# A change to a kernel

A Trainium2 kernel in Tile. Each change is traced through the code before it is run; then its result is given, and at the end why.

## The inputs

From the reference program:

~~~python
D_MODEL = 1024
BATCH = 1
SEQ = 256
DEPTH = 2
D_MIX = D_MODEL
FOX_HEADS = 8
FOX_HEAD_DIM = 64
FOX_WIDTH = FOX_HEADS * FOX_HEAD_DIM
Q_BLOCK = 128
S5_WIDTH = D_MIX - FOX_WIDTH
S5_GROUP = 16
S5_GROUPS = S5_WIDTH // S5_GROUP
S5_STATE = 64
EVEN_IN = 3 * FOX_WIDTH + FOX_HEADS + S5_WIDTH
MLSTM_HEADS = 8
MLSTM_HEAD_DIM = D_MIX // MLSTM_HEADS
MLSTM_CHUNK = 64
CONV_WIDTH = 4
ODD_IN = 4 * D_MIX + 2 * MLSTM_HEADS
N_GROUPS = 4
EXPERTS_PER_GROUP = 4
N_EXPERTS = N_GROUPS * EXPERTS_PER_GROUP
EXPERT_TOP_K = 2
D_EXPERT = 256
DN_ALPHA = (2 * DEPTH) ** 0.25
DN_BETA = (8 * DEPTH) ** -0.25
N_EVEN = (DEPTH + 1) // 2
N_ODD = DEPTH // 2
LN_EPS = 1e-5
DEPTH_2 = 1
A_HEADS = 8
A_HEAD_DIM = 128
IDX_HEADS = 8
IDX_DIM = 64
TOPK_MAX = 256
REL_BUCKETS = 32
REL_MAX_DIST = 128
B_HEADS = 8
B_HEAD_DIM = D_MODEL // B_HEADS
B_CHUNK = 64
C_HEADS = 4
C_QK_DIM = 256
C_V_DIM = 512
C_CHUNK = 128
EXPERTS_PER_GROUP_2 = 8
N_EXPERTS_2 = N_GROUPS * EXPERTS_PER_GROUP_2
EPS = 1e-6
def setup_inputs(seed=0):
    out = dict(first_inputs(seed))
    for name, value in second_inputs(seed + 1).items():
        if name != "x":
            out[name + "_2"] = value
    return out
def setup_inputs(seed=0):
    import zlib
    import numpy as np
    out = dict(_drawn_inputs(seed))
    spreads = {}
    factors = {'s5_a_re': 64.0,
     's5_a_im': 42.584,
     's5_log_dt': 39.256,
     's5_b_re': 37.808,
     's5_b_im': 46.528,
     's5_c_re': 48.616,
     's5_c_im': 36.528,
     's5_b_glu': 8.0,
     'mlstm_conv_b': 8.0,
     'mlstm_i_bias': 8.0,
     'moe_b_group': 5.889,
     'moe_b_expert': 7.767,
     'rel_bias_2': 2.746,
     'norm2_g_2': 3.362,
     'hgrn_norm_g_2': 8.0,
     'router_group_b_2': 8.0,
     'router_expert_b_2': 8.0}
    for name, (base, spread) in spreads.items():
        noise = np.random.default_rng([zlib.crc32(name.encode()), seed]).standard_normal(out[name].shape)
        drawn = base * np.exp(spread * noise) if base else spread * noise
        out[name] = jnp.asarray(drawn.astype(out[name].dtype))
    for name, factor in factors.items():
        out[name] = (out[name] * factor).astype(out[name].dtype)
    return out
~~~

## The kernel

This version passes the check below. Parts that the changes do not touch are left out, as marked.

~~~python
import math
from contextlib import ExitStack, contextmanager
import numpy as np
import concourse.bass as bass
import concourse.tile as tile
from concourse import mybir
F32 = mybir.dt.float32
F32R = mybir.dt.float32r
BF16 = mybir.dt.bfloat16
I32 = mybir.dt.int32
U16 = mybir.dt.uint16
AF = mybir.ActivationFunctionType
ALU = mybir.AluOpType
AX = mybir.AxisListType
PSUM = bass.MemoryType.PSUM
# ... lines 16 to 24 left out
C_ID, C_CM, C_CMT, C_US, C_M16, C_DESC, C_IOTA, C_SEL, C_REV, C_OC, C_SLOT, C_OH8, C_END = (
# ... lines 26 to 28 left out
VEC_AT = {n: sum(w for _, w in VEC[:i]) for i, (n, _) in enumerate(VEC)}
# ... lines 30 to 32 left out
def constants():
# ... lines 34 to 39 left out
    c[:, C_M16] = (p // 16) % 2 == 0
    c[:, C_M16 + 1] = (p // 16) % 2 == 1
# ... lines 42 to 51 left out
    for i, m in enumerate((64, 32, 16, 8, 4, 2, 1)):
# ... lines 53 to 72 left out
    return {"cst": c, "lvl": lv, "rot": rot, "dec": dec.astype(np.float32), "boh": oh}
# ... lines 74 to 78 left out
def feat(v):
    return np.ascontiguousarray(v.reshape(-1, 128).T)
# ... lines 81 to 90 left out
def prepare(a):
# ... lines 92 to 94 left out
    o["ew"] = np.concatenate([tiles_of(w[:, 1544:2056]), tiles_of(w[:, :1536])], 0)
# ... lines 96 to 103 left out
    def rs(t):
        return t.reshape(16, 128).T
# ... lines 106 to 114 left out
    v["cw"] = np.concatenate([a["mlstm_conv_w"][0].T.reshape(16, 128, 4).transpose(1, 0, 2),
# ... lines 116 to 143 left out
    for name, width in (("aq", 1024), ("ak", 1024), ("av", 1024), ("iq", 512), ("ik", 64), ("iw", 8), ("bq", 1024),
                        ("bf", 1024), ("bi", 1024), ("bg", 1024), ("cq", 1024), ("ck", 1024), ("cv", 2048),
# ... lines 146 to 163 left out
WI_UNITS = (("iq", 0), ("aq", 0), ("ak", 0), ("av", 0), ("aq", 1), ("ak", 1), ("av", 1),
            ("bf", 0), ("bq", 0), ("ga", 0), ("ga", 1), ("bi", 0), ("bg", 0), ("bf", 1), ("bq", 1), ("bi", 1), ("bg", 1),
            ("cq", 0), ("ck", 0), ("gb", 0), ("gb", 1), ("cv", 0), ("cg", 0), ("cv", 1), ("cg", 1),
            ("cq", 1), ("ck", 1), ("gc", 0), ("gc", 1), ("cv", 2), ("cg", 2), ("cv", 3), ("cg", 3))
WI_AT = {u: i for i, u in enumerate(WI_UNITS)}
class Stop(Exception):
    pass
class Net:
# ... lines 172 to 181 left out
    def phase(self, name, **banks):
        assert sum(banks.values()) <= 8
        with self.tc.tile_pool(name=name, bufs=1, reuse_waits="tile") as p, \
                self.tc.tile_pool(name=name + "_late", bufs=1, reuse_waits="tile") as self.late, \
                self.tc.tile_pool(name=name + "_ps", bufs=1, space=PSUM, reuse_waits="tile") as pp:
# ... lines 187 to 189 left out
    def wider_ring(self, l, n, m):
        base = self.rings
        with self.tc.tile_pool(name=f"ring{l}", bufs=n, reuse_waits="tile") as r, \
                self.tc.tile_pool(name=f"ring{l}b", bufs=m, reuse_waits="tile") as r2:
# ... lines 194 to 197 left out
    def ps(self, tag):
        b = self.pp.tile([128, 512], F32, name=tag, tag=tag, bufs=self.banks[tag])
        return b
# ... lines 201 to 203 left out
    def weights(self, src):
# ... lines 205 to 207 left out
        shape = src.shape
# ... lines 209 to 216 left out
        self.nc.sync.dma_start(v, src)
        return v
    def pieces(self, name, i, n=2):
        return [self.A[name][n * i + j] for j in range(n)]
# ... lines 221 to 223 left out
    def split_now(self, w):
# ... lines 225 to 228 left out
        if self.marks is not None:
            m = self.mp.tile([128, 1], F32, name="mark")
            self.nc.gpsimd.tensor_copy(m, lo[:, 0, :1].bitcast(F32))
            self.marks.append(m)
        return hi, lo
    def halves(self, hi, lo, v):
        self.nc.scalar.activation(hi, v, AF.Copy)
        self.nc.vector.tensor_tensor(lo, v, hi.bitcast(F32), op=ALU.subtract)
# ... lines 237 to 241 left out
    def dense_feat(self, hT, srcs, evac):
        c = 0
        q = None
        for src in srcs:
            w = self.weights(src)
            nk, n = w.shape[1], w.shape[2]
            step = min(n, 1024 // nk)
            for s0 in range(0, n, step):
                hi, lo = self.split(w[:, :, s0:s0 + step])
                for j in range(step // 128):
                    if q is None:
                        q = self.ps("z").rearrange("p (c t) -> p c t", c=2)
                    s = slice(128 * j, 128 * j + 128)
                    for k in range(nk):
                        self.mm3(q[:, c % 2, :], (hi[:, k, s], lo[:, k, s]), (hT[0][:, k, :], hT[1][:, k, :]), k == 0, k == nk - 1)
                    c += 1
                    if c % 2 == 0:
                        evac(c - 2, q)
                        q = None
        if q is not None:
            evac(c - 1, q)
    def dense_tok(self, hT, srcs, evac):
        q = [self.ps("z"), self.ps("z")]
        for c, src in enumerate(srcs):
            w = self.weights(src)
            cs = slice(256 * c, 256 * c + 256)
            for k0 in range(0, 8, 4):
                hi, lo = self.split(w[:, k0:k0 + 4, :])
                for b in range(2):
                    s = slice(128 * b, 128 * b + 128)
# ... lines 272 to 276 left out
    def dense_out(self, parts, name, evac):
        q = [[self.ps("z"), self.ps("z")], [self.ps("z"), self.ps("a")]]
        for h in range(2):
            hT = parts[h]
            for c in range(2):
                w = self.weights(self.A[name][2 * h + c])
                u = [self.split(w[:, k0:k0 + 2, :]) for k0 in (0, 2)]
                for k0, b in ((0, 0), (0, 1), (2, 0), (2, 1)) if not (h and c) else ((0, 0), (2, 0), (0, 1), (2, 1)):
                    s = slice(128 * b, 128 * b + 128)
# ... lines 286 to 292 left out
    def transposed(self, src, put, tag):
        nc = self.nc
        for k in range(0, 8, 2):
            q = self.ps(tag)
            v = q.rearrange("p (k t) -> p k t", k=2)
            for j in range(2):
                for b in range(2):
                    nc.tensor.transpose(v[:, j, b * 128:(b + 1) * 128], src[:, b, (k + j) * 128:(k + j + 1) * 128], self.ident)
            put(k, v)
    def copy_to(self, dst):
        nc = self.nc
        def put(k, v):
            if k % 4:
                nc.vector.tensor_copy(dst[:, k:k + 2, :], v)
            else:
                nc.scalar.activation(dst[:, k:k + 2, :], v, AF.Copy)
# ... lines 309 to 312 left out
    def halves_to(self, dst):
        return lambda k, v: self.halves(dst[0][:, k:k + 2, :], dst[1][:, k:k + 2, :], v)
    def powm(self, out, in_, scale, eps):
        nc = self.nc
        t = self.sm.tile([128, 1], F32, name="pw")
        nc.vector.tensor_scalar(t, in_, scale, eps, op0=ALU.mult, op1=ALU.add)
        nc.gpsimd.tensor_tensor(out, t, self.mhalf, op=ALU.pow)
    def normalise(self, x, out=None, rows=()):
# ... lines 321 to 325 left out
        for n in range(2):
# ... lines 327 to 331 left out
            if rows:
                nc.vector.scalar_tensor_tensor(o[:, n], x[:, n], m, rows[0][:, 0], op0=ALU.subtract, op1=ALU.mult)
                nc.vector.scalar_tensor_tensor(o[:, n], o[:, n], r, rows[0][:, 1], op0=ALU.mult, op1=ALU.add)
            else:
                nc.vector.tensor_scalar(o[:, n], x[:, n], m, r, op0=ALU.subtract, op1=ALU.mult)
    def row_pair(self, t, i):
        src = self.A["lnr"]
        self.nc.gpsimd.dma_start(t, bass.AP(tensor=src.tensor, offset=src.offset + 2048 * i, ap=[[0, 128], [1024, 2], [1, 1024]]))
# ... lines 340 to 347 left out
    def gained(self, p, gT, bT, put):
        nc = self.nc
        def f(k, v):
            t = self.w2(p, [2, 256], "gt")
            nc.scalar.activation(t[:, 0], v[:, 0], AF.Identity, scale=gT[:, k:k + 1], bias=bT[:, k:k + 1])
# ... lines 353 to 355 left out
    def gained_to(self, dst, gT, bT):
        def f(k, v):
            for j in range(2):
                self.nc.scalar.activation(dst[:, k + j], v[:, j], AF.Identity, scale=gT[:, k + j:k + j + 1], bias=bT[:, k + j:k + j + 1])
# ... lines 360 to 375 left out
    def run(self):
        tc, nc, A = self.tc, self.nc, self.A
        with ExitStack() as es:
# ... lines 379 to 392 left out
            cst = cp.tile([128, C_END], F32, name="cst")
            self.vec = cp.tile([128, V_END], F32, name="vec")
            nc.scalar.dma_start(cst[:, :128], A["cst"][:, :128])
            for n in range(2):
                nc.sync.dma_start(x[:, n], A["x"][n])
            self.cst = cst
            self.ident = cst[:, C_ID:C_ID + 128]
# ... lines 400 to 403 left out
            self.oh128 = cst[:, C_OH8:C_OH8 + 1024].rearrange("p (h q) -> p h q", h=8)
            self.oh = cst[:36, C_OH8:C_OH8 + 1024].rearrange("p (h q) -> p h q", h=8)
# ... lines 406 to 412 left out
            try:
                self.mixer0(x)
                self.moe(0, x)
                with tc.tile_pool(name="extra", bufs=3, reuse_waits="tile") as r:
# ... lines 417 to 424 left out
        at = VEC_AT[name]
        return self.vec[:n, at:at + dict(VEC)[name]]
    def consts(self):
        nc, A, cst = self.nc, self.A, self.cst
        nc.sync.dma_start(self.vec, A["vec"])
        nc.sync.dma_start(cst[:, 128:], A["cst"][:, 128:])
        for i, c in enumerate((C_ID, C_CM, C_CMT, C_US)):
            nc.gpsimd.tensor_copy(self.cb[:, i], cst[:, c:c + 128])
        nc.gpsimd.memset(self.cb[:, 4], 1.0)
    def ones_column(self, r, m):
        return self.cst[:, C_OC + 36 - r:C_OC + 36 - r + m]
    def modulation_start(self):
# ... lines 437 to 439 left out
        nc.scalar.activation(e, ct, AF.Exp, scale=-1.0)
# ... lines 441 to 443 left out
    def modulation(self, p, js, every, bufs, after):
        nc, A, ct = self.nc, self.A, self.v("ct")
        def bits():
            for j in js:
# ... lines 448 to 462 left out
                m = slice(4 * j, 4 * j + 4)
# ... lines 464 to 474 left out
    def rows(self, vec, tag):
        nc = self.nc
        out = []
        for n in range(2):
            q = self.ps(tag)
            for c in range(4):
                d = self.sm.tile([128, 128], F32, name="diag")
                nc.scalar.activation(d, self.ident, AF.Identity, scale=vec[:, 4 * n + c:4 * n + c + 1])
                nc.tensor.matmul(q[:, 128 * c:128 * c + 128], self.ones[:, :128], d, start=True, stop=True)
            out.append(q)
        return out
    def toeplitz_rows(self, p):
# ... lines 487 to 489 left out
        oh = self.w2(p, [512], "oh")
# ... lines 491 to 493 left out
        r = self.w2(p, [512], "r")
        nc.vector.tensor_copy(r[:8], q[:8, :])
        nc.gpsimd.dma_start(self.rr, r[:8])
    def s5_lambda(self, T, ar, ai, ld):
        nc = self.nc
        dt, e, th, r, g, lre, lim = T
        n = lre
        nc.scalar.activation(dt, ld, AF.Exp)
        nc.vector.tensor_mul(e, ar, dt)
        nc.scalar.activation(e, e, AF.Exp)
        nc.vector.tensor_mul(th, ai, dt)
        nc.vector.tensor_scalar(n, th, 1.0 / TWO_PI, MAGIC, op0=ALU.mult, op1=ALU.add)
        nc.vector.tensor_scalar(n, n, MAGIC, None, op0=ALU.subtract)
        nc.vector.scalar_tensor_tensor(r, n, -RPC1, th, op0=ALU.mult, op1=ALU.add)
        nc.vector.scalar_tensor_tensor(r, n, -RPC2, r, op0=ALU.mult, op1=ALU.add)
        nc.vector.scalar_tensor_tensor(r, n, -RPC3, r, op0=ALU.mult, op1=ALU.add)
        nc.vector.tensor_scalar(g, r, math.pi / 2, -TWO_PI, op0=ALU.is_gt, op1=ALU.mult)
        nc.vector.scalar_tensor_tensor(g, r, math.pi / 2, g, op0=ALU.add, op1=ALU.add)
        nc.vector.tensor_scalar(r, r, PI_LO, -PI_LO, op0=ALU.min, op1=ALU.max)
        nc.vector.tensor_scalar(g, g, PI_LO, -PI_LO, op0=ALU.min, op1=ALU.max)
    def s5_lambda2(self, T):
        nc = self.nc
        dt, e, th, r, g, lre, lim = T
        nc.scalar.activation(lim, r, AF.Sin)
        nc.scalar.activation(lre, g, AF.Sin)
        nc.vector.tensor_mul(lre, lre, e)
        nc.vector.tensor_mul(lim, lim, e)
    def cmul(self, eng, re, im, t, ar, ai, br, bi, neg_im=False):
        eng.tensor_tensor(re, ar, br, op=ALU.mult)
        eng.tensor_tensor(t, ai, bi, op=ALU.mult)
        eng.tensor_tensor(re, re, t, op=ALU.subtract)
        eng.tensor_tensor(im, ar, bi, op=ALU.mult)
        eng.tensor_tensor(t, ai, br, op=ALU.mult)
        if neg_im:
            eng.tensor_scalar(im, im, -1.0, None, op0=ALU.mult)
            eng.tensor_tensor(im, im, t, op=ALU.subtract)
        else:
            eng.tensor_tensor(im, im, t, op=ALU.add)
# ... lines 532 to 589 stand in the diff
        for g in range(2):
            h = slice(64 * g, 64 * g + 64)
            nc.vector.tensor_copy(cd[h, 0, :, 16 * g:16 * g + 16], cc[h, 0])
            nc.vector.tensor_copy(cd[h, 1, :, 16 * g:16 * g + 16], cc[h, 2])
        return bd, lam, hop, nl, cd, cc, sd
    def w8(self, p, shape, name, dt=F32, tag="w8", n=None):
        t = p.tile([128, 2048], dt, name=name, tag=tag, bufs=self.bufs[tag])
        return self.shaped(t, shape)
    def w4(self, p, shape, name, tag="w4"):
        t = p.tile([128, 1024], F32, name=name, tag=tag, bufs=self.bufs[tag])
        return self.shaped(t, shape)
    def w2(self, p, shape, name, tag="w2"):
        t = p.tile([128, 512], F32, name=name, tag=tag, bufs=self.bufs[tag])
        return self.shaped(t, shape)
    def shaped(self, t, shape):
        n = 1
        for d in shape:
            n *= d
        v = t[:, :n]
        if len(shape) == 2:
            v = v.rearrange("p (a b) -> p a b", a=shape[0])
        elif len(shape) == 3:
            v = v.rearrange("p (a b c) -> p a b c", a=shape[0], b=shape[1])
        elif len(shape) == 4:
            v = v.rearrange("p (a b c d) -> p a b c d", a=shape[0], b=shape[1], c=shape[2])
        return v
# ... lines 616 to 634 stand in the diff
        def step(dst, src, n, lr, li, nli, c):
            T1 = p.tile([128, 2, 4, 32], F32, name=f"Ta{c % 2}")
            T2 = p.tile([128, 2, 4, 32], F32, name=f"Tb{c % 2}")
            sh = [128, 4, n]
            li, nli = (v.unsqueeze(2).to_broadcast(sh) for v in (li, nli))
            nc.vector.tensor_tensor(T1[:, :, :, :n], src, lr.unsqueeze(1).unsqueeze(3).to_broadcast([128, 2, 4, n]), op=ALU.mult)
            nc.gpsimd.tensor_tensor(T2[:, 0, :, :n], src[:, 1], nli, op=ALU.mult)
# ... lines 642 to 685 stand in the diff
    def softmax_rows(self, src, nh, P, on_act=False):
        nc = self.nc
        nm = self.sm.tile([128, 4], F32, name="nm")
        sm = self.sm.tile([128, 4], F32, name="smx")
        nc.vector.tensor_reduce(nm[:, :nh], src, axis=AX.X, op=ALU.max, negate=True)
        for i in range(nh):
            nc.scalar.activation(P[:, i, :], src[:, i, :], AF.Exp, bias=nm[:, i:i + 1], accum_out=sm[:, i:i + 1])
        nc.vector.reciprocal(sm[:, :nh], sm[:, :nh])
        for i in range(nh):
            if on_act:
                nc.scalar.activation(P[:, i, :], P[:, i, :], AF.Copy, scale=sm[:, i:i + 1])
            else:
                nc.vector.tensor_scalar(P[:, i, :], P[:, i, :], sm[:, i:i + 1], None, op0=ALU.mult)
    def transpose_blocks(self, src, nh, b, PT0, PT1, tag):
        nc = self.nc
        t = self.ps(tag)
        tv = t.rearrange("p (h k) -> p h k", h=nh)
        for i in range(nh):
            for kb in range(b + 1):
                ks = slice(kb * 128, (kb + 1) * 128)
                nc.tensor.transpose(tv[:, i, ks], src[:, i, ks], self.ident)
        nc.vector.tensor_copy(PT0[:, :, b * 128:(b + 1) * 128], tv[:, :, :128])
        if b:
            nc.scalar.activation(PT1, tv[:, :, 128:], AF.Copy)
    def log_sigmoid(self, p, v, name):
        nc = self.nc
        a = p.tile([36, 256], F32, name=name + "a")
        nc.scalar.activation(a, v, AF.Abs)
        nc.scalar.activation(a, a, AF.Exp, scale=-1.0)
        nc.scalar.activation(a, a, AF.Ln, bias=1.0)
        r = p.tile([36, 256], F32, name=name + "r")
        nc.vector.scalar_tensor_tensor(r, v, 0.0, a, op0=ALU.min, op1=ALU.subtract)
        return r
    def attn_out(self, a00, a01, a11, v, o):
        nc = self.nc
        nc.tensor.matmul(o[:, :128], v(0), a00, start=True, stop=True)
        nc.tensor.matmul(o[:, 128:256], v(0), a01, start=True, stop=False)
        nc.tensor.matmul(o[:, 128:256], v(1), a11, start=False, stop=True)
    def gate_in(self, p, hT, w, bias, name):
        t = p.tile([36, 256], F32, name=name)
        self.dense_feat(hT, [w], lambda c, v: self.nc.scalar.activation(t, v[:36, 0, :], AF.Identity, bias=bias))
# ... lines 727 to 738 stand in the diff
                t = self.w4(p, [4, 256], name, tag=tag)
# ... lines 740 to 746 stand in the diff
            self.s5(p, uT, prm, yg)
            qT = proj(1, "qT", "qkv", 0.125)
            kT = proj(2, "kT", "qkv")
            f = self.gate_in(p, hT, A["ewf"], self.v("fb", 36), "f")
            ls = self.log_sigmoid(p, f, "ls")
            cn = p.tile([128, 256], F32, name="cn")
            nc.gpsimd.memset(cn, 0.0)
            nc.vector.tensor_tensor_scan(cn[:36], self.ones[:36], ls, 0.0, op0=ALU.mult, op1=ALU.add)
            nc.vector.tensor_scalar(cn[:36], cn[:36], -1.0, None, op0=ALU.mult)
            v = self.w4(p, [2, 512], "v", tag="qkv")
            self.dense_tok(hT, self.pieces("ew", 3), lambda b, q: nc.scalar.activation(v[:, b, :], q, AF.Copy))
            att = self.pair4(self.late, "att", "a")
            self.fox(p, qT, kT, v, cn, att)
            self.toeplitz_rows(p)
            self.modulation_start()
            self.hgrn_bounds()
            y2 = self.pair4(self.late, "y2", "y2")
            sd = prm[6]
            yp = self.pair4(p, "yp", "cl0")
            self.halves(*yp, yg)
            def glu(c, v):
                for j in range(2):
                    sg = self.w2(p, [256], "sg")
                    nc.scalar.activation(sg, v[:, j, :], AF.Sigmoid, bias=sd[:, 1, c + j:c + j + 1])
                    nc.vector.tensor_mul(sg, yg[:, c + j, :], sg)
                    self.halves(y2[0][:, c + j, :], y2[1][:, c + j, :], sg)
            self.dense_feat(yp, [A["wglu"][0]], glu)
            self.w_out(p, (att, y2), "ewo", x)
        self.normalise(x)
        self.stop("m0")
    def pair4(self, p, name, tag):
        t = self.w8(p, [2, 4, 256], name, F32R, tag=tag)
        return t[:, 0], t[:, 1]
    def w_out(self, p, parts, name, x):
        def put(b, c, z):
            cs = slice(512 * c, 512 * c + 512)
            self.nc.vector.scalar_tensor_tensor(x[:, b, cs], x[:, b, cs], ALPHA, z, op0=ALU.mult, op1=ALU.add)
        self.dense_out(parts, name, put)
    def fox(self, p, qT, kT, v, cn, att):
        nc = self.nc
        PT0 = self.w8(p, [8, 256], "PT0", tag="PT0")
        PT1 = self.w4(p, [8, 128], "PT1", tag="PT1")
        for blk in range(2):
            w = 128 * (blk + 1)
            n = 512 // w
            for g in range(8 // n):
# ... lines 793 to 795 left out
                for i, h in enumerate(hs):
                    r = slice(64 * (h % 2), 64 * (h % 2) + 64)
# ... lines 798 to 801 left out
                P = self.w2(p, [512], "P", tag="P")
                Pv = P.rearrange("p (h k) -> p h k", h=n)
                self.softmax_rows(sv, n, Pv, True)
                hd = slice(hs[0], hs[-1] + 1, 2)
                self.transpose_blocks(Pv, n, blk, PT0[:, hd], PT1[:, hd], "a")
        for c in range(0, 4, 2):
            o = self.ps("a")
            ov = o.rearrange("p (c t) -> p c t", c=2)
            for j in range(2):
                for e in range(2):
                    h = 2 * (c + j) + e
                    self.attn_out(PT0[:, h, :128], PT0[:, h, 128:], PT1[:, h], lambda kb: v[:, kb, h * 64:(h + 1) * 64],
                                  ov[64 * e:64 * e + 64, j, :])
            self.halves(att[0][:, c:c + 2, :], att[1][:, c:c + 2, :], ov)
    def route(self, p, hT, l, ne, rw, rb):
        nc, A = self.nc, self.A
        nr = 4 + 4 * ne
        q = self.ps("t")
        for k in range(8):
            nc.tensor.matmul(q[:nr, :256], rw[:, k, :], hT[:, k, :], start=k == 0, stop=k == 7)
        lT = p.tile([128, 512], F32, name="lT", tag="evh", bufs=2)[:nr, :256]
        nc.scalar.activation(lT, q[:nr, :256], AF.Identity, bias=rb)
        q = self.ps("o")
        qv = q[:, :2 * nr].rearrange("p (b n) -> p b n", b=2)
        for b in range(2):
            nc.tensor.transpose(qv[:, b], lT[:, b * 128:(b + 1) * 128], self.ident[:nr, :nr])
        def t2(name, n=None):
            t = p.tile([128, 2] + ([n] if n else []), F32, name=name)
            return t
        el, el1, el2, m8, s1, s2 = (t2(n, 8) for n in ("el", "el1", "el2", "m8", "s1", "s2"))
        for t, v in ((el, GONE), (s1, -GONE), (s2, -GONE)):
            nc.vector.memset(t, v)
        lg = t2("lg", nr)
        nc.vector.tensor_copy(lg, qv)
        G, E = lg[:, :, :4], lg[:, :, 4:].rearrange("p b (g e) -> p b g e", g=4)
        gm, gp, gs, m1, x, w1, w2 = (t2(n) for n in ("gm", "gp", "gs", "m1", "xw", "w1", "w2"))
        eg, og = t2("eg", 4), t2("og", 4)
        nc.vector.tensor_reduce(gm, G, axis=AX.X, op=ALU.max, negate=True)
        for b in range(2):
            nc.scalar.activation(eg[:, b], G[:, b], AF.Exp, bias=gm[:, b:b + 1], accum_out=gs[:, b:b + 1])
        src = eg if l < 2 else G
        nc.vector.tensor_reduce(gp, src, axis=AX.X, op=ALU.max)
        T = p.tile([128, 2, 4, ne], F32, name="rT")
        for b in range(2):
            nc.vector.scalar_tensor_tensor(og[:, b], src[:, b], gp[:, b:b + 1], self.cst[:, C_DESC:C_DESC + 4], op0=ALU.is_ge, op1=ALU.mult)
        nc.vector.tensor_reduce(gp, og, axis=AX.X, op=ALU.max)
        for b in range(2):
            nc.vector.scalar_tensor_tensor(T[:, b], og[:, b].unsqueeze(2).to_broadcast([128, 4, ne]), gp[:, b:b + 1], E[:, b], op0=ALU.is_ge, op1=ALU.mult)
        nc.vector.tensor_reduce(el[:, :, :ne], T.rearrange("p b g e -> p b e g"), axis=AX.X, op=ALU.add)
        nc.vector.tensor_tensor(og, og, gp.unsqueeze(2).to_broadcast([128, 2, 4]), op=ALU.is_ge)
        ogb = og.unsqueeze(3).to_broadcast([128, 2, 4, ne])
        if l < 2:
            nc.vector.tensor_reduce(m1, el[:, :, :ne], axis=AX.X, op=ALU.max, negate=True)
# ... lines 855 to 861 left out
        o1, o2 = t2("o1", ne), t2("o2", ne)
# ... lines 863 to 865 left out
        def weigh():
# ... lines 867 to 880 left out
            nc.vector.tensor_mul(w2, w1, x)
            for b in range(2):
                nc.vector.tensor_scalar(o2[:, b], o2[:, b], w2[:, b:b + 1], None, op0=ALU.mult)
# ... lines 884 to 888 left out
    def router(self, po, l, nr, gT, bT):
        nc = self.nc
        rw = self.v(f"rw{l}").rearrange("p (k n) -> p k n", k=8)
        w = po.tile([128, 8, nr], F32, name="rwg")
        rb = po.tile([128, 1], F32, name="rbg")[:nr]
        nc.vector.tensor_tensor(w, rw, gT.unsqueeze(2).to_broadcast([128, 8, nr]), op=ALU.mult)
        q = self.ps("t")
        for k in range(8):
            nc.tensor.matmul(q[:nr, :1], rw[:, k], bT[:, k:k + 1], start=k == 0, stop=k == 7)
        nc.vector.tensor_add(rb, q[:nr, :1], self.v(f"rb{l}", nr))
        return w, rb
    def moe_core(self, l, h, gT, bT, add, end, po, first=None, last=None):
        tc, nc, A = self.tc, self.nc, self.A
        ne = 4 if l < 2 else 8
        NE, C = 4 * ne, 64 if l < 2 else 32
        cap = self.cap[l]
        per = 128 // C
        F = 256 if l < 2 else 512
        over = po.tile([128, 2, NE], F32, name="over")
        cnt = po.tile([128, 1], I32, name="cnt")
        hh = po.tile([128, 2, 1024], F32R, name="hh")
        hl = po.tile([128, 2, 1024], F32R, name="hl")
        self.bufs = {"w2": 1}
        with self.phase(f"moe{l}", y=4, o=3, t=1) as p:
            rw, rb = self.router(po, l, 4 + NE, gT, bT)
# ... lines 914 to 939 left out
            def gather(n):
                es = slice(n * NE // 4, (n + 1) * NE // 4)
                sh = [128, NE // 4, C]
                io = self.cst[:, C_IOTA:C_IOTA + C].unsqueeze(1).to_broadcast(sh)
                P = p.tile([128, 2, NE // 4, C], F32R, name="P", bufs=2)
                Pv = places[n] = P.rearrange("p b e c -> p b (e c)")
                for b in range(2):
                    nc.vector.tensor_tensor(P[:, b], px[:, b, es].unsqueeze(2).to_broadcast(sh), io, op=ALU.is_equal)
                x = xg[n] = xtile("xg")
                for d in range(0, 8, 2):
                    q = self.ps("o").rearrange("p (d s) -> p d s", d=2)
                    for j in range(2):
                        i = 0
                        ds = slice((d + j) * 128, (d + j + 1) * 128)
# ... lines 954 to 957 left out
                    nc.scalar.activation(x[:, d], q[:, 0], AF.Identity, scale=gT[:, d:d + 1], bias=bT[:, d:d + 1])
# ... lines 959 to 962 left out
            nc.vector.tensor_reduce(mx, tot, axis=AX.X, op=ALU.max)
# ... lines 964 to 972 left out
            def hidden(g):
# ... lines 974 to 977 left out
                gs, Pv = slice(g % 2 * 128, g % 2 * 128 + 128), places[g // 2]
# ... lines 979 to 981 left out
                for b in range(2):
                    nc.tensor.transpose(q[:, 128 * b:128 * b + 128], Pv[:, b, gs].bitcast(F32), self.ident)
                PT = p.tile([128, 256], F32R, name="PT", bufs=2)
                nc.scalar.activation(PT, q[:, :256], AF.Copy)
                ws = p.tile([128, 1], F32, name="ws", bufs=2)
                wm = p.tile([128, 2, per], F32, name="wm", bufs=2)
                sl = self.cst[:, C_SLOT + 2 * (per == 4):C_SLOT + 2 * (per == 4) + per]
                nc.vector.tensor_tensor(wm, q[:, 256:256 + 2 * per].rearrange("p (i e) -> p i e", i=2), sl.unsqueeze(1).to_broadcast([128, 2, per]), op=ALU.mult)
                nc.vector.tensor_reduce(ws, wm.rearrange("p i e -> p (i e)"), axis=AX.X, op=ALU.add)
                return self.expert_hidden(p, l, g, xg[g // 2], per, C, F), PT, ws
            ahead = [hidden(0)]
            for g in range(8):
                if l < 2 and g < 7:
                    ahead.append(hidden(g + 1))
                self.expert_out(p, l, g, *ahead.pop(0), y, per, C, F)
                if l == 2 and g < 7:
                    ahead.append(hidden(g + 1))
# ... lines 999 to 1014 left out
    def slots_product(self, srcs, lhs, nk, per, C):
        k0 = 0
        o = self.ps("o")
        for w in srcs:
            for k in range(w.shape[2]):
                for e in range(per):
                    self.nc.tensor.matmul(o[C * e:C * e + C, :], lhs(k0, e), w[:, e, k, :], start=k0 == 0, stop=k0 == nk - 1,
                                          tile_position=(0, C * e), skip_group_check=True)
# ... lines 1023 to 1040 left out
    def expert_out(self, p, l, g, hid, PT, ws, y, per, C, F):
        nc, A = self.nc, self.A
        nf = F // 128
        hT = p.tile([128, nf, 128], F32, name="hidT", bufs=2 if l < 2 else 1)
        q = self.ps("t")
        qv = q[:, :F].rearrange("p (f t) -> p f t", f=nf)
        for f in range(nf):
            nc.tensor.transpose(qv[:, f, :], hid[:, f * 128:(f + 1) * 128], self.ident)
        nc.vector.tensor_copy(hT, qv)
        for n in range(2):
# ... lines 1051 to 1054 left out
            nc.scalar.activation(hi, o, AF.Identity, scale=ws)
            nc.vector.scalar_tensor_tensor(lo, o, ws, hi.bitcast(F32), op0=ALU.mult, op1=ALU.subtract)
            for b in range(2):
                for i, v in enumerate((hi, lo)):
                    nc.tensor.matmul(y[2 * b + n], PT[:, b * 128:(b + 1) * 128], v, start=g == 0 and i == 0,
                                     stop=g == 7 and i == 1)
    def expert_rest(self, p, l, e, hT, over, add, per, F):
        nc, A = self.nc, self.A
        g, i = divmod(e, per)
        def load(src):
            t = p.tile([128, 2048], F32, name="fw", bufs=2)
            v = t[:, :src.shape[1] * src.shape[2]].rearrange("p (k n) -> p k n", k=src.shape[1])
            nc.sync.dma_start(v, src)
# ... lines 1068 to 1086 left out
        for b in range(2):
# ... lines 1088 to 1092 left out
            for f in range(nf):
                nc.tensor.transpose(qv[:, f, :], s[:, f * 128:(f + 1) * 128], self.ident)
            nc.vector.tensor_copy(hd[:, :, b * 128:(b + 1) * 128], qv)
        o = [self.ps("o") for _ in range(4)]
        for n in range(2):
            k0 = 0
            for src in ([A[f"dn{l}"][g, n]] if l < 2 else [A["dn2"][g, n, j] for j in range(4)]):
                w = load(src[:, i])
# ... lines 1101 to 1108 left out
    def moe(self, l, h):
        nc, A = self.nc, self.A
        with self.wider_ring(l, 11 - len(self.extra), 1), self.tc.tile_pool(name=f"moe{l}o", bufs=1, reuse_waits="tile") as po:
            raws = []
            def add(p, b, n, q, more=False):
                c = slice(n * 512, (n + 1) * 512)
# ... lines 1115 to 1121 left out
            def affine(after):
                own = po.tile([128, 2, 1024], F32, name="own", tag="raw")
# ... lines 1124 to 1128 left out
                raws.append(po.tile([128, 2, 1024], F32, name="raw", tag="raw"))
# ... lines 1130 to 1137 left out
            self.moe_core(l, h, gT, bT, add, end, po, affine, following if l else None)
        self.stop(f"f{l}")
    def mixer1(self, x):
        tc, nc, A = self.tc, self.nc, self.A
        self.bufs = {"w2": 2}
        with self.phase("m1", z=3, a=4, n=1) as p:
# ... lines 1144 to 1155 left out
            B = p.tile([36, 256], F32, name="B")
            nc.vector.tensor_tensor_scan(B, on, ls, 0.0, op0=ALU.mult, op1=ALU.add)
            nc.vector.tensor_sub(gi, gi, B)
# ... lines 1159 to 1162 left out
            nc.vector.tensor_sub(em, nm, B)
            nc.scalar.activation(em, em, AF.Exp)
            q = self.ps("a")
            for b in range(2):
                nc.tensor.transpose(q[:, 36 * b:36 * b + 36], gi[:, b * 128:(b + 1) * 128], self.ident[:36, :36])
# ... lines 1168 to 1171 left out
            for half in range(2):
                qk = []
                for i in range(2):
                    qt = p.tile([128, 4, 256], F32, name=f"qk{i}", bufs=2)
                    qk.append(qt)
                    def conv(c, z):
                        t = p.tile([128, 2, 256], F32, name="cv", bufs=2)
                        for j in range(2):
                            ch = 8 * i + 4 * half + c + j
                            nc.scalar.activation(t[:, j], z[:, j], AF.Identity, bias=cw[:, ch, 4:5], scale=cw[:, ch, 3:4])
# ... lines 1182 to 1185 left out
                    self.dense_feat(hT, self.pieces("ow", 2 * i + half), conv)
                v = p.tile([128, 2, 512], F32, name="v", bufs=2)
                self.dense_tok(hT, self.pieces("ow", 4 + half), lambda b, z: nc.scalar.activation(v[:, b], z, AF.Copy))
                num, den = self.mlstm_heads(p, half, qk[0], qk[1], v, nm, aT)
                so = late.tile([128, 4, 256], F32, name="so", bufs=2)
                self.dense_feat(hT, self.pieces("ow", 6 + half),
# ... lines 1192 to 1199 left out
    def mlstm_heads(self, p, half, qT, kT, v, nm, aT):
# ... lines 1201 to 1204 left out
        for i in range(4):
# ... lines 1206 to 1216 left out
            sd = p.tile([128, 384], F32, name="sd", bufs=4)
            nc.vector.scalar_tensor_tensor(sd, s[:, :384], 128.0 ** -0.5, D, op0=ALU.mult, op1=ALU.mult)
            blocks = [sd[:, j * 128:(j + 1) * 128] for j in range(3)]
            o = self.ps("a")
            self.attn_out(*blocks, lambda kb: v[:, kb, i * 128:(i + 1) * 128], o[:, :256])
            nc.scalar.activation(num[:, i], o[:, :256], AF.Copy)
            m = r0 + 4
            oc = self.ones_column(r0 + i, m)
            nc.tensor.matmul(den[:m, :256], oc, sd[:, :256], start=i == 0, stop=False, skip_group_check=True)
            nc.tensor.matmul(den[:m, 128:256], oc, sd[:, 256:], start=False, stop=i == 3, skip_group_check=True)
        return num, den
    def mlstm_out(self, p, half, num, den, so, em, hs):
        nc = self.nc
        rs = slice(32 * half, 32 * half + 4)
# ... lines 1231 to 1243 left out
    def wi(self, name, i):
        return self.pieces("wi", WI_AT[name, i])
    def feat_in(self, p, hT, name, i, tag, func=AF.Copy, scale=1.0):
        dst = self.w4(p, [4, 256], name, tag=tag)
        self.dense_feat(hT, self.wi(name, i),
                        lambda c, v: self.nc.scalar.activation(dst[:, c:c + 2, :], v, func, scale=scale))
        return dst
    def tok_in(self, p, hT, name, i, tag):
        dst = self.w4(p, [2, 512], name, tag=tag)
        self.dense_tok(hT, self.wi(name, i), lambda b, q: self.nc.scalar.activation(dst[:, b, :], q, AF.Copy))
        return dst
    def gates(self, hT, name):
        return [self.feat_in(self.late, hT, name, c, "gate", AF.Sigmoid) for c in range(2)]
    def merge(self, oT, name, i, sg, first=False):
        nc, merged = self.nc, self.merged
        def put(e, v):
# ... lines 1260 to 1262 left out
            else:
                t = self.w2(self.late, [2, 256], "mg", tag="mg")
# ... lines 1265 to 1267 left out
        self.dense_feat(oT, self.pieces(name, i), put)
        self.busy = False
    def mixer2(self, x):
        tc, nc, A = self.tc, self.nc, self.A
        self.bufs = {"w2": 2, "pq": 2, "pk": 2, "pv": 2, "pg": 2, "W": 2, "qw": 2, "bc": 1, "AT": 1, "AO": 1, "ot": 1,
                     "gate": 2, "mg": 2, "oT": 3}
        with self.phase("m2", z=3, a=4, r=1) as p:
# ... lines 1275 to 1279 left out
            nc.scalar.activation(xn[:, 0], x[:, 0], AF.Copy, scale=self.irms[:, :1])
# ... lines 1281 to 1331 left out
            for k in range(0, 8, 2):
                o = slice(k % 4, k % 4 + 2)
                self.halves(mh[k // 4][0][:, o], mh[k // 4][1][:, o], merged[:, k:k + 2])
            g1 = [self.w2(late, [512], "g1", tag="mg") for _ in range(2)]
# ... lines 1336 to 1389 left out
    def dsa(self, p, hT, ma, half, oa):
# ... lines 1391 to 1401 left out
        PT0 = self.w4(p, [4, 256], "PT0", tag="AT")
        PT1 = self.w2(p, [4, 128], "PT1", tag="AO")
# ... lines 1404 to 1431 left out
    def hgrn_bounds(self):
        nc = self.nc
        lr, e = self.v("lbr"), self.lb
# ... lines 1435 to 1447 left out
    def hgrn_weights(self, p, hT, half, e, lv):
# ... lines 1449 to 1463 left out
        AT = self.w4(p, [4, 2, 128], "AT", tag="AT")
        AO = self.w2(p, [4, 128], "AO", tag="AO")
# ... lines 1466 to 1503 left out
    def hgrn_out(self, p, hT, half, st, e, ob):
        nc, A = self.nc, self.A
        AT, AO = st
        hng = self.v("hng")
        self.busy = True
        bi = self.tok_in(p, hT, "bi", half, "pv")
# ... lines 1510 to 1534 left out
    def retention_weights(self, p, hT, rot, half):
# ... lines 1536 to 1538 left out
        def rotated(name, tag):
            dst = self.w4(p, [4, 256], name, tag=tag)
# ... lines 1541 to 1587 left out
    def moe2(self, x):
        nc, A = self.nc, self.A
        with self.wider_ring(2, 10, 3), self.tc.tile_pool(name="moe2o", bufs=1, reuse_waits="tile") as po:
# ... lines 1591 to 1636 left out
~~~

## The check

Each version is built for the chip and then run in the instruction-level simulator with its race detector on. The run must end, and the outputs must be finite and agree with the reference within bounds. A version can fail by a data race, a semaphore race, a deadlock, NaN or inf, wrong values, a read of memory that it has not written, or a refusal by the build. The simulator fills memory that was never written with NaN and refuses most reads of bytes that still belong to an earlier tile. Tile gives a tile its slot at its first write; tiles of one tag take their slots in the order in which the code first writes them, while other ready work may be reordered; a deadlock over slots is found when the kernel is built.

## Change 1, to the kernel above

~~~diff
--- before.py
+++ after.py
@@ -532,58 +532,63 @@
     def s5_params(self, p, small):
         nc, A = self.nc, self.A
         cc = p.tile([128, 3, 16, 16], F32, name="cc")
-        bd = p.tile([128, 2, 4, 2, 64], F32, name="bd")
-        lam = p.tile([128, 8, 2, 16], F32, name="lam")
+        bd = p.tile([128, 4, 2, 4, 2, 64], F32, name="bd")
+        lam = p.tile([128, 4, 2, 16], F32, name="lam")
         hop = p.tile([128, 5, 2, 16], F32, name="hop")
         nl = p.tile([128, 6, 16], F32, name="nl")
         cd = p.tile([128, 2, 16, 32], F32, name="cd")
         sd = self.v("s5d").rearrange("p (i c) -> p i c", i=2)
         sb, pb = small
         nc.scalar.dma_start(cc[:, :2], A["s5c"])
-        ar, ai, br, bi = pb[:, 0], pb[:, 1], pb[:, 3], pb[:, 4]
+        ar, ai, t2, br, bi = (pb[:, i] for i in range(5))
         TB = self.w8(p, [7, 4, 64], "T", tag="X")
         TB = [TB[:, i] for i in range(7)]
+        B = self.w8(p, [4, 2, 4, 64], "B", tag="PT0")
         T = p.tile([128, 7, 16], F32, name="T2")
         T = [T[:, i] for i in range(7)]
-        w = p.tile([128, 2, 4, 16], F32, name="T3")
+        w = p.tile([128, 2, 16], F32, name="T3")
         po, ve = nc.gpsimd, nc.vector
-        self.s5_lambda(TB, ar, ai, pb[:, 2])
+        self.s5_lambda(TB, ar, ai, t2)
         self.s5_lambda(T, sb[:, 0], sb[:, 1], sb[:, 2])
         self.s5_lambda2(TB)
         self.s5_lambda2(T)
-        zi, t, zr, u, bb, lre, lim = TB
-        d = u
+        d, zi, nr, zr, t, lre, lim = TB
         ve.tensor_mul(d, ar, ar)
-        po.tensor_mul(t, ai, ai)
-        ve.tensor_add(d, d, t)
+        po.tensor_mul(t2, ai, ai)
+        ve.tensor_add(d, d, t2)
         ve.reciprocal(d, d)
-        ve.tensor_scalar(lre, lre, 1.0, None, op0=ALU.subtract)
-        ve.tensor_mul(zr, lre, ar)
-        ve.tensor_mul(bb, lim, ai)
-        ve.tensor_add(zr, zr, bb)
+        ve.tensor_scalar(nr, lre, 1.0, None, op0=ALU.subtract)
+        ve.tensor_mul(zr, nr, ar)
+        ve.tensor_mul(t, lim, ai)
+        ve.tensor_add(zr, zr, t)
         ve.tensor_mul(zr, zr, d)
         po.tensor_mul(zi, lim, ar)
-        po.tensor_mul(t, lre, ai)
-        po.tensor_sub(zi, zi, t)
+        po.tensor_mul(t2, nr, ai)
+        po.tensor_sub(zi, zi, t2)
         po.tensor_mul(zi, zi, d)
-        ve.tensor_mul(bb, zr, br)
-        po.tensor_mul(t, zi, bi)
-        ve.tensor_sub(bb, bb, t)
-        ve.tensor_mul(lre, zr, bi)
-        po.tensor_mul(lim, zi, br)
-        ve.tensor_add(lre, lre, lim)
-        for i, b in enumerate((bb, lre)):
+        for k in range(4):
+            (xr, xi), (yr, yi) = ((zr, zi), (br, bi)) if k == 0 else ((lre, lim), (B[:, k - 1, 0], B[:, k - 1, 1]))
+            ve.tensor_mul(B[:, k, 0], xr, yr)
+            ve.tensor_mul(t, xi, yi)
+            ve.tensor_sub(B[:, k, 0], B[:, k, 0], t)
+            po.tensor_mul(B[:, k, 1], xr, yi)
+            po.tensor_mul(t2, xi, yr)
+            po.tensor_add(B[:, k, 1], B[:, k, 1], t2)
             for g in range(2):
-                nc.vector.tensor_scalar(bd[:, i, :, g, :], b, self.cst[:, C_M16 + g:C_M16 + g + 1], None, op0=ALU.mult)
+                m = self.cst[:, C_M16 + g:C_M16 + g + 1]
+                if g:
+                    nc.scalar.activation(bd[:, k, :, :, g, :], B[:, k], AF.Copy, scale=m)
+                else:
+                    ve.tensor_scalar(bd[:, k, :, :, g, :], B[:, k], m, None, op0=ALU.mult)
         nc.vector.tensor_copy(lam[:, 0, 0], T[5])
         nc.vector.tensor_copy(lam[:, 0, 1], T[6])
-        nc.vector.tensor_scalar(nl[:, 0], lam[:, 0, 1], -1.0, None, op0=ALU.mult)
-        for n in (1, 2, 4):
+        for n in (1, 2):
             lr, li = (lam[:, n - 1:n, i].to_broadcast([128, n, 16]) for i in range(2))
-            self.cmul(nc.vector, lam[:, n:2 * n, 0], lam[:, n:2 * n, 1], w[:, 0, :n], lam[:, :n, 0], lam[:, :n, 1], lr, li)
-        nc.vector.tensor_copy(hop[:, 0], lam[:, 7])
-        for k in range(1, 5):
-            self.cmul(nc.vector, hop[:, k, 0], hop[:, k, 1], T[0], hop[:, k - 1, 0], hop[:, k - 1, 1], hop[:, k - 1, 0], hop[:, k - 1, 1])
+            self.cmul(nc.vector, lam[:, n:2 * n, 0], lam[:, n:2 * n, 1], w[:, :n], lam[:, :n, 0], lam[:, :n, 1], lr, li)
+        for k in range(5):
+            v = hop[:, k - 1] if k else lam[:, 3]
+            self.cmul(nc.vector, hop[:, k, 0], hop[:, k, 1], T[0], v[:, 0], v[:, 1], v[:, 0], v[:, 1])
+        nc.vector.tensor_scalar(nl[:, 0], lam[:, 3, 1], -1.0, None, op0=ALU.mult)
         nc.vector.tensor_scalar(nl[:, 1:], hop[:, :, 1, :], -1.0, None, op0=ALU.mult)
         nc.gpsimd.memset(cd, 0.0)
         nc.vector.tensor_scalar(cc[:, 2], cc[:, 1], -1.0, None, op0=ALU.mult)
@@ -616,19 +621,31 @@
     def s5_far(self, p, prm, c, cl):
         nc = self.nc
         lam, cc = prm[1], prm[5]
-        G = [128, 8, 4, 16]
+        G = [128, 4, 4, 16]
         j = slice(4 * c, 4 * c + 4)
         cr, ci, nci = (cc[:, i, j].unsqueeze(1).to_broadcast(G) for i in range(3))
         lr, li = (lam[:, :, i, j].unsqueeze(3).to_broadcast(G) for i in range(2))
         for o, x, y in ((0, (cr, lr), (ci, li)), (1, (nci, lr), (cr, li))):
-            t = self.w2(p, [8, 4, 16], "ft")
-            u = self.w2(p, [8, 4, 16], "fu")
+            t = self.w2(p, [4, 4, 16], "ft")
+            u = self.w2(p, [4, 4, 16], "fu")
             nc.gpsimd.tensor_tensor(t, *x, op=ALU.mult)
             nc.gpsimd.tensor_tensor(u, *y, op=ALU.mult)
             nc.vector.tensor_tensor(t, t, u, op=ALU.subtract)
             for g in range(2):
                 h = slice(64 * g, 64 * g + 64)
                 nc.scalar.activation(cl[h, :, o, :, 16 * g:16 * g + 16], t[h], AF.Copy)
+    def s5_turned(self, p, bd):
+        nc = self.nc
+        bt = p.tile([128, 2, 16, 32], F32, name="bt")
+        for i in range(2):
+            b = self.ps("s")
+            for j in range(16):
+                c, q = divmod(j, 4)
+                h = slice(32 * q, 32 * q + 32)
+                nc.tensor.matmul(b[:, 32 * j:32 * j + 32], bd[h, 0, i, c].rearrange("p a b -> p (a b)"), self.ident[h, h],
+                                 start=True, stop=True, tile_position=(32 * q, 0))
+            nc.scalar.activation(bt[:, i], b.rearrange("p (j n) -> p j n", j=16), AF.Copy)
+        return bt
     def s5(self, p, uT, prm, yg):
         nc = self.nc
         bd, lam, hop, nl, cd, cc, sd = prm
@@ -642,44 +659,66 @@
             nc.gpsimd.tensor_tensor(T2[:, 1, :, :n], src[:, 0], li, op=ALU.mult)
             nc.vector.tensor_add(dst, dst, T1[:, :, :, :n])
             nc.vector.tensor_add(dst, dst, T2[:, :, :, :n])
-        cls = []
-        for i in range(2):
-            cl = self.w8(p, [8, 2, 4, 32], f"cl{i}", tag=f"cl{i}")
-            nc.gpsimd.memset(cl, 0.0)
-            cls.append(cl)
+        bt = self.s5_turned(p, bd)
+        cl2 = self.w8(p, [2, 4, 256], "cl", tag="cl0")
+        nc.gpsimd.memset(cl2, 0.0)
+        kt = self.w4(p, [2, 512], "kt", tag="kt")
+        nc.gpsimd.memset(kt, 0.0)
         for c in range(4):
-            cl = cls[c % 2]
+            cl = cl2[:, c % 2].rearrange("p j (o q n) -> p j o q n", o=2, q=4)
             j = slice(4 * c, 4 * c + 4)
-            X = self.w8(p, [2, 4, 8, 32], "X", tag="X")
-            for q in range(4):
-                h = slice(32 * q, 32 * q + 32)
-                b = self.ps("s")
-                for i in range(2):
-                    nc.tensor.matmul(b[:, i * 256:(i + 1) * 256], bd[h, i, c].rearrange("p a b -> p (a b)"), uT[h, c, :],
-                                     start=True, stop=True, tile_position=(32 * q, 0))
-                nc.scalar.activation(X[:, :, q].rearrange("p r s n -> p r n s"),
-                                     b.rearrange("p (r n s) -> p r n s", r=2, n=32), AF.Copy)
+            z = self.ps("s")
+            zv = z.rearrange("p (r q m) -> p r q m", r=2, q=4)
+            for i in range(2):
+                for q in range(4):
+                    h = slice(32 * q, 32 * q + 32)
+                    for k in range(4):
+                        nc.tensor.matmul(zv[:, i, q], bd[h, k, i, c].rearrange("p a b -> p (a b)"),
+                                         uT[h, c, 3 - k], start=k == 0, stop=k == 3,
+                                         tile_position=(32 * q, 0))
+            zh = zv.rearrange("p r q (n h) -> p r q h n", h=2)
+            Rm = p.tile([128, 2, 4, 64], F32, name="R", bufs=2)
+            R = Rm.rearrange("p r q (n h) -> p r q h n", h=2)
+            H = p.tile([128, 2, 4, 32], F32, name="H", bufs=2)
+            nc.gpsimd.memset(R[:, :, :, 0, :1], 0.0)
+            for r in range(2):
+                nc.scalar.activation(R[:, r, :, 1, :], zh[:, r, :, 0, :], AF.Copy)
+                nc.scalar.activation(H[:, r], zh[:, r, :, 1, :], AF.Copy)
             self.s5_far(p, prm, c, cl)
-            for s in range(1, 8):
-                step(X[:, :, :, s, :], X[:, :, :, s - 1, :], 32, lam[:, 0, 0, j], lam[:, 0, 1, j], nl[:, 0, j], c)
-            H = p.tile([128, 2, 4, 32], F32, name="H", bufs=2)
-            nc.vector.tensor_copy(H, X[:, :, :, 7, :])
+            l4 = lam[:, 3, 0, j], lam[:, 3, 1, j], nl[:, 0, j]
+            step(H, R[:, :, :, 1, :], 32, *l4, c)
             for k in range(5):
                 d = 1 << k
                 step(H[:, :, :, d:], H[:, :, :, :32 - d], 32 - d, hop[:, k, 0, j], hop[:, k, 1, j], nl[:, k + 1, j], c)
+            for r in range(2):
+                nc.scalar.activation(R[:, r, :, 0, 1:], H[:, r, :, :31], AF.Copy)
+            step(R[:, :, :, 1, :], R[:, :, :, 0, :], 32, *l4, c)
+            b = self.ps("s")
+            for q in range(4):
+                h = slice(32 * q, 32 * q + 32)
+                for i in range(2):
+                    nc.tensor.matmul(b[h, :32], bt[:, i, 4 * c + q], cd[:, i, 4 * c + q], start=i == 0, stop=i == 1,
+                                     skip_group_check=True, tile_position=(0, 32 * q))
+                for i in range(2):
+                    nc.tensor.matmul(b[h, 32:128], bt[:, i, 4 * c + q], cl[:, :3, i, q], start=i == 0, stop=i == 1,
+                                     skip_group_check=True, tile_position=(0, 32 * q))
+            K = kt[:, c % 2].rearrange("p (k q n) -> p k q n", k=4, q=4)
+            for q in range(4):
+                h = slice(32 * q, 32 * q + 32)
+                nc.scalar.activation(K[h, :, q], b[h, :128].rearrange("p (k n) -> p k n", k=4), AF.Copy)
             y = self.ps("y")
-            for i in range(2):
-                for q in range(4):
-                    nc.tensor.matmul(y[32 * q:32 * q + 32, :256], cd[:, i, 4 * c + q, :], X[:, i, q].rearrange("p s n -> p (s n)"),
-                                     start=i == 0, stop=False, skip_group_check=True, tile_position=(0, 32 * q))
-            for s in range(8):
+            for k in range(4):
+                nc.tensor.matmul(y[:, 64 * k:256], K[:, k].rearrange("p q n -> p (q n)"),
+                                 uT[:, c, :4 - k].rearrange("p s m -> p (s m)"), start=k == 0, stop=False, skip_group_check=True)
+            for s in range(4):
                 for i in range(2):
                     for q in range(4):
-                        nc.tensor.matmul(y[32 * q:32 * q + 32, 32 * s + 1:32 * s + 32], cl[:, s, i, q, :], H[:, i, q, :31],
-                                         start=False, stop=s == 7 and i == 1, skip_group_check=True, tile_position=(0, 32 * q))
+                        nc.tensor.matmul(y[32 * q:32 * q + 32, 64 * s:64 * s + 64], cl[:, s, i, q, :],
+                                         Rm[:, i, q], start=False, stop=s == 3 and i == 1,
+                                         skip_group_check=True, tile_position=(0, 32 * q))
             yt = yg[:, c, :]
-            nc.vector.scalar_tensor_tensor(yt.rearrange("p (n s) -> p n s", n=32), uT[:, c, :].rearrange("p (n s) -> p n s", n=32),
-                                           sd[:, 0, c:c + 1], y[:, :256].rearrange("p (s n) -> p n s", s=8),
+            nc.vector.scalar_tensor_tensor(yt.rearrange("p (m s) -> p s m", s=4), uT[:, c],
+                                           sd[:, 0, c:c + 1], y[:, :256].rearrange("p (s m) -> p s m", s=4),
                                            op0=ALU.mult, op1=ALU.add)
             self.show(f"s5y{c}", yt)
         nc.scalar.activation(yg, yg, AF.Gelu_apprx_tanh)
@@ -727,12 +766,12 @@
         return t
     def mixer0(self, x):
         tc, nc, A = self.tc, self.nc, self.A
-        self.bufs = {"h": 2, "qkv": 3, "PT0": 1, "PT1": 1, "X": 2, "cl0": 1, "cl1": 1, "u": 2, "w2": 3, "P": 2, "a": 1, "y2": 1}
+        self.bufs = {"h": 2, "qkv": 3, "PT0": 1, "PT1": 1, "X": 1, "cl0": 1, "kt": 1, "u": 2, "w2": 3, "P": 2, "a": 1, "y2": 1}
         with self.phase("m0", z=3, a=2, s=2, y=1) as p:
             hT = [self.w8(p, [8, 256], n, F32R, tag="h") for n in ("hTh", "hTl")]
             sb = p.tile([128, 3, 16], F32, name="sb")
             nc.scalar.dma_start(sb, A["s5s"])
-            pb = self.w8(p, [5, 4, 64], "pb", tag="X")
+            pb = self.w8(p, [5, 4, 64], "pb", tag="cl0")
             nc.scalar.dma_start(pb, A["s5b"])
             self.transposed(x, self.halves_to(hT), "a")
             def proj(i, name, tag, sc=1.0):
@@ -740,7 +779,11 @@
                 self.dense_feat(hT, self.pieces("ew", i),
                                 lambda c, v: nc.scalar.activation(t[:, c:c + 2, :], v, AF.Copy, scale=sc))
                 return t
-            uT = proj(0, "uT", "u")
+            uT = self.w4(p, [4, 256], "uT", tag="u").rearrange("p c (s m) -> p c s m", s=4)
+            def segments(c, v):
+                for i in range(2):
+                    nc.scalar.activation(uT[:, c + i], v[:, i].rearrange("p (m s) -> p s m", s=4), AF.Copy)
+            self.dense_feat(hT, self.pieces("ew", 0), segments)
             self.consts()
             prm = self.s5_params(p, (sb, pb))
             yg = self.w4(p, [4, 256], "yg", tag="u")
~~~

### Trace

1. The hunks, in order.
- s5_params: `bd` grows to [128,4,2,4,2,64], `lam` shrinks to 4 powers, a new tile `B` takes tag "PT0", `t2` is `pb[:, 2]` reused as scratch, a k loop forms four B powers, `hop` starts from `lam[:, 3]` squared, and `nl[:, 0]` comes from `lam[:, 3, 1]`.
- s5_far: `G` and the "w2" temporaries go from 8 to 4 steps.
- New s5_turned: 16 matmuls per PSUM tile of tag "s", `tile_position=(32 * q, 0)`, evacuated to `bt`.
- s5 body: `cl2` (tag "cl0") and `kt` (tag "kt") replace `cls`; `X` is removed; `z` (tag "s") takes 32 matmuls per chunk; new `Rm`, `H`; a second "s" tile `b` forms `K`; `y` gets full-array matmuls, then column-tiled ones.
- mixer0: "X" goes to 1 slot, "cl1" is dropped, "kt" is added, `pb` moves to tag "cl0", and `uT` is written permuted by `segments`.

2. Slots. Can a one-slot tag deadlock? Tag "cl0" holds `pb`, then `cl2`, then `yp`. The last readers of `pb` are the k loop (`po.tensor_mul(t2, xi, yr)`, `po.tensor_add`), and none depends on `cl2`; `memset(cl2, 0.0)` follows them. Tag "PT0" holds `B`, read last by the `bd` writes, then fox's `PT0`. Tag "X" now holds only `TB`. Tag "s" has 2 banks, and each tile is evacuated by ScalarE before the next but one is written. No cycle appears.

3. s5_params, aliases. s5_lambda names the seven slices dt, e, th, r, g, lre, lim; after s5_lambda2 only slices 5 and 6 are live. `d, zi, nr, zr, t, lre, lim = TB` overwrites slices 0 to 4 only. `t2` is read by `activation(dt, ld, AF.Exp)` before `po.tensor_mul(t2, ai, ai)` overwrites it, a dependency on one tile that Tile tracks. `nr` keeps `lre` intact for k = 1..3. `B[:, k]` is written before its reads: k = 0 uses `br, bi`, k = 3 reads `B[:, 2]`. `B` is 4·2·4·64 = 2048 elements and fits the tile. GpSimd touches SBUF only. The operand `bd[:, k, :, :, g, :]` has three free dims; the ISA layout is 4-D, and whether the builder takes it for an activation is not shown.

4. Powers. n = 1 gives λ², n = 2 gives λ³ and λ⁴, so `lam[:, 3]` is λ⁴. `hop[0]` is λ⁸ and `hop[4]` is λ¹²⁸, as before. `w[:, :2]` fits [128,2,16].

5. s5_turned by hand, i = 0. One call `b = self.ps("s")` gives [128,512] fp32, one 2 KiB bank. j = 0: c = 0, q = 0, row tile 0, columns 0..31. j = 1: q = 1, row tile 32, columns 32..63. j = 2: row tile 64, columns 64..95. j = 3: row tile 96, columns 96..127. j = 4 returns to row tile 0, and j = 15 is row tile 96, columns 480..511. The stationary operand is 32×128, so every matmul writes partitions 0..127, all four quadrants of that bank.

6. Are consecutive matmuls kept apart? They share no output bytes and no semaphore is written between them; Tile gives two TensorE instructions queue order only, which does not suffice across row tiles. The Trainium skill, "TensorE: Matmul & The Clock Gate", states that matmuls start and end in program order but that those in distinct row groups run concurrently, starts about 4 ns apart. Order of completion therefore does not exclude overlap. The Trainium skill, "PSUM — Partial Sum Buffer", states that different row tiles may not access one bank at the same time, that software must synchronise them, and that such writes with 4 or more fp32 columns raised the collision error. These write 32 columns each. The suspicion holds: j = 0 and j = 1 collide in one bank and quadrant.

7. What the removed block had. The old loop called `b = self.ps("s")` inside `for q in range(4)`, so each row tile owned its PSUM tile, and a bank was reused only after the ScalarE evacuation of its earlier tile, which itself waited for the matmuls. Those waits leave with the block. s5_turned evacuates only after all 16 matmuls.

8. The `z` loop repeats the pattern. `z` is one bank; `zv[:, i, q]` is columns 256i + 64q onward, 64 wide. For c = 0, i = 0: q = 0 runs k = 0..3 at row tile 0, then q = 1, k = 0 runs at row tile 32 with `start=True` in the same bank, directly behind q = 0, k = 3. The last group, i = 1, q = 3, follows row tile 64 likewise. Each group finishes issuing before the next start, so the written-bits are sound in program order; the overlap across row tiles remains, in every chunk.

9. Reads after writes in s5. `R[:, :, :, 0, :1]` is memset, `R[..., 1, :]` comes from `zh`, and `R[:, r, :, 0, 1:]` from `H[:, r, :, :31]`, so all 64 columns of `Rm` are written before the `y` matmuls. `H` is fully written from `zh[..., 1, :]`. `cl2` and `kt` are memset whole; `K[h, :, q]` fills only diagonal blocks, the same ones when c + 2 reuses the half. `cl` rearranges 256 as 2·4·32. All of `uT` is written by `segments` at c = 0 and c = 2.

10. Remaining PSUM groups. The second `b` uses column tiles on disjoint quadrants, which may share a bank; per quadrant the group on `:32` ends before the start on `32:128`, which clears bits and not data. In `y`, k = 0 starts over columns 0..255 of all quadrants, and later matmuls accumulate. The full-array and column-tiled matmuls all use row position 0.

11. Values. With t = 4m + s, segment sums are Σₖ λᵏB·u[4m+3−k]. `H` combines even and odd segments through λ⁴ and scans with λ⁸. `R` at index m holds the state at the end of segment m − 1. `K[0]` = CB, `K[k]` = CλᵏB, and the far term uses λ^(s+1). The algebra matches the old recurrence.

12. Space. `bd` gains 12 KiB, `bt` 4, "kt" 4 and `R` 4; "X" and "cl1" free 8 KiB each. Net growth is about 7 KiB per partition; the total cannot be formed, as the pool sizes are left out.

13. Weighing. Slots, initialisation and values close. The unsynchronised row-tile writes into one bank are present on every schedule, first in s5_turned at j = 1, then in each `z`. A refusal for space or for an operand shape would come earlier but is only possible. The forecast is a PSUM bank conflict, a data race.

Verdict before the run: it fails with a data race (chance of passing: 14 in 100).

### Result

The version failed with a data race.

~~~text
PsumBankConflict: PSUM bank conflict (core 0): PE WRITE(s_403) and the earlier PE WRITE(s_403) both use PSUM bank 5, partitions 0-31, and nothing orders them: the earlier instruction is PE instruction #133 and engine PE is only synchronized with PE instructions through #112. PSUM collision: two Tensor Engine matmuls from different row tiles (stationary operands at SBUF partitions 0 and 32, tiling mode 32x128) write the same PSUM bank quadrant (partitions 0-127 and 0-127) without ordering. The PE array runs different row tiles of one tiling mode concurrently; on trn2 this is NRT error 1004 (PSUM_COLLISION) at 4 or more fp32 columns per matmul and silently wrong sums at 1-2 columns.
Prior Instruction I-404 :  PE Matmult wait:S[Activation_49]>=29 out=[dt.float32@s_403_set:[[512, 128], [1, 32]]] in=[dt.float32@cst_73_set:[[1817, 32], [1, 32]], dt.float32@bd_260_set:[[4096, 32], [1, 128]]] start_tensor_calc=True stop_tensor_calc=True tile_size=(32, 128) tile_position=(0, 0) 
Current Instruction I-405 :  PE Matmult out=[dt.float32@s_403_set+32:[[512, 128], [1, 32]]] in=[dt.float32@cst_73_set+58176:[[1817, 32], [1, 32]], dt.float32@bd_260_set+131072:[[4096, 32], [1, 128]]] start_tensor_calc=True stop_tensor_calc=True tile_size=(32, 128) tile_position=(32, 0) 
~~~

## Trying a fix

Step 6 found this fault: I-404 and I-405 are j = 0 and j = 1 of `s5_turned`, row tiles 0 and 32 writing bank 5. One repair is one row tile per bank there; four whole transposes fill the same columns. Step 8's `z` loop can take one tile per q.

~~~diff
--- before.py
+++ after.py
@@ -640,9 +640,7 @@
         for i in range(2):
             b = self.ps("s")
-            for j in range(16):
-                c, q = divmod(j, 4)
-                h = slice(32 * q, 32 * q + 32)
-                nc.tensor.matmul(b[:, 32 * j:32 * j + 32], bd[h, 0, i, c].rearrange("p a b -> p (a b)"), self.ident[h, h],
-                                 start=True, stop=True, tile_position=(32 * q, 0))
+            for c in range(4):
+                nc.tensor.matmul(b[:, 128 * c:128 * c + 128], bd[:, 0, i, c].rearrange("p a b -> p (a b)"), self.ident,
+                                 start=True, stop=True)
             nc.scalar.activation(bt[:, i], b.rearrange("p (j n) -> p j n", j=16), AF.Copy)
         return bt
@@ -668,21 +666,20 @@
             cl = cl2[:, c % 2].rearrange("p j (o q n) -> p j o q n", o=2, q=4)
             j = slice(4 * c, 4 * c + 4)
-            z = self.ps("s")
-            zv = z.rearrange("p (r q m) -> p r q m", r=2, q=4)
-            for i in range(2):
-                for q in range(4):
-                    h = slice(32 * q, 32 * q + 32)
-                    for k in range(4):
-                        nc.tensor.matmul(zv[:, i, q], bd[h, k, i, c].rearrange("p a b -> p (a b)"),
-                                         uT[h, c, 3 - k], start=k == 0, stop=k == 3,
-                                         tile_position=(32 * q, 0))
-            zh = zv.rearrange("p r q (n h) -> p r q h n", h=2)
             Rm = p.tile([128, 2, 4, 64], F32, name="R", bufs=2)
             R = Rm.rearrange("p r q (n h) -> p r q h n", h=2)
             H = p.tile([128, 2, 4, 32], F32, name="H", bufs=2)
             nc.gpsimd.memset(R[:, :, :, 0, :1], 0.0)
-            for r in range(2):
-                nc.scalar.activation(R[:, r, :, 1, :], zh[:, r, :, 0, :], AF.Copy)
-                nc.scalar.activation(H[:, r], zh[:, r, :, 1, :], AF.Copy)
+            for q in range(4):
+                h = slice(32 * q, 32 * q + 32)
+                z = self.ps("s")
+                zv = z[:, :128].rearrange("p (r m) -> p r m", r=2)
+                for i in range(2):
+                    for k in range(4):
+                        nc.tensor.matmul(zv[:, i], bd[h, k, i, c].rearrange("p a b -> p (a b)"),
+                                         uT[h, c, 3 - k], start=k == 0, stop=k == 3,
+                                         tile_position=(32 * q, 0))
+                zh = zv.rearrange("p r (n h) -> p r h n", h=2)
+                nc.scalar.activation(R[:, :, q, 1, :], zh[:, :, 0, :], AF.Copy)
+                nc.scalar.activation(H[:, :, q], zh[:, :, 1, :], AF.Copy)
             self.s5_far(p, prm, c, cl)
             l4 = lam[:, 3, 0, j], lam[:, 3, 1, j], nl[:, 0, j]
~~~

`s5_turned` then has no row tiles, and each `z` bank holds one q until ScalarE has evacuated it, so a bank passes to another row tile only behind a wait. Both "s" banks suffice, and no SBUF is added. The new risk is slot turnover, five "s" tiles per chunk, but each evacuation is independent of later ones. A wrong value or a second conflict in `b` or `y`, hidden by this stop, is possible but unlikely. Chance of passing: 82 in 100.

The patched version passed the check.

The run confirms that the patched program is free of the conflict in `s5_turned` and in `z` and that its values agree within bounds; it was not run on a chip. This is a cure: `s5_turned` no longer uses row tiles, and each `z` tile has one. In `z`, q + 2 takes its bank only after the evacuation of q. The `z` hunk was not tested alone. The printed code shows no other place to mend.

## Why change 1 failed

The rule is in the Trainium skill, "PSUM — Partial Sum Buffer": different row tiles may not access one bank at the same time, and software must synchronise them. It reports error 1004 at 4 or more fp32 columns; these matmuls write 32, so a chip would be harmed too. Before the change, `b = self.ps("s")` stood inside the q loop, so a bank passed to another row tile only behind a ScalarE evacuation.

The trace in hindsight. Steps 5 and 6 decided it and hold: they named the colliding pair before the run. The failing run already settled two open doubts, since it reached the simulator: the build accepted the space of step 12 and the `bd[:, k, :, :, g, :]` operand of step 3. The passing run bears out the slots of step 2 and, within the bounds of the check, the algebra of step 11, which the patch leaves as it was. Step 8's conflict in `z` was never reported by a run, as the failing version stopped earlier; it rests on the same rule. Step 1 is wrong to list `H` as new: the old code had the same tile and only `Rm` was added, which changes nothing in the forecast. Step 9's "at c = 0 and c = 2" rested on weight shapes that are left out, and step 12 had no pool total.

To carry over. When a change packs several row-tiled matmuls into one PSUM tile, check whether the row in `tile_position` varies between two allocations of that tile, and if it does, whether anything makes the later row tile wait until the earlier one has finished. Disjoint columns and program order do not keep different row tiles of one tiling mode apart in one bank quadrant.
